# A change to a kernel

A Trainium2 kernel in Tile. Each change is traced through the code before it is run; then its result is given, and at the end why.

## The inputs

From the reference program:

~~~python
D_MODEL = 1024
BATCH = 1
SEQ = 256
DEPTH = 2
GRID_W = 64
CTX_LEN = 256
EPS = 1e-6
ROPE_BASE = 10000.0
ATTN_BLOCK = 128
A_HEADS = 4
A_DK = 128
A_DV = 128
A_WIDTH = A_HEADS * A_DK
HGRN_CHUNK = 16
B_HEADS = 4
B_HALF = 64
B_DV = 2 * B_HALF
B_WIDTH = B_HEADS * B_DV
EVEN_IN = 5 * A_WIDTH + 3 * B_WIDTH
C_HEADS = 16
C_KV_HEADS = 4
C_HEAD_DIM = 64
C_WINDOW = 128
ODD_IN = (C_HEADS + 2 * C_KV_HEADS) * C_HEAD_DIM
N_EXPERTS = 16
N_GROUPS = 4
EXPERTS_PER_GROUP = N_EXPERTS // N_GROUPS
TOP_K = 2
D_EXPERT = 1024
MOE_BLOCK = 128
N_EVEN = (DEPTH + 1) // 2
N_ODD = DEPTH // 2
F32 = jnp.float32
DEPTH_2 = 1
F_GROUP_W = 128
F_WIDTH = D_MODEL // 2
F_GROUPS = F_WIDTH // F_GROUP_W
D_INNER = (3 * D_MODEL) // 2
SSD_HEAD_DIM = 64
SSD_HEADS = D_INNER // SSD_HEAD_DIM
SSD_GROUPS = 4
D_STATE = 128
CONV_W = 3
CHUNK = 128
CONV_CH = D_INNER + 2 * SSD_GROUPS * D_STATE
N_BRANCH = 2
P_IN = F_WIDTH + D_INNER + CONV_CH + 2 * SSD_HEADS + N_BRANCH * D_MODEL
EC_FACTOR = 2
def setup_inputs(seed=0):
    out = dict(first_inputs(seed))
    for name, value in second_inputs(seed + 1).items():
        if name != "x":
            out[name + "_2"] = value
    return out
def setup_inputs(seed=0):
    import zlib
    import numpy as np
    out = dict(_drawn_inputs(seed))
    spreads = {}
    factors = {'hgrn_lb_logits': 3.872,
     'hgrn_onorm_g': 3.215,
     'swa_sink': 8.0,
     'norm_ffn_post_2': 4.029,
     'd_skip_2': 2.953}
    for name, (base, spread) in spreads.items():
        noise = np.random.default_rng([zlib.crc32(name.encode()), seed]).standard_normal(out[name].shape)
        drawn = base * np.exp(spread * noise) if base else spread * noise
        out[name] = __import__('jax').numpy.asarray(drawn.astype(out[name].dtype))
    for name, factor in factors.items():
        out[name] = (out[name] * factor).astype(out[name].dtype)
    return out
~~~

## The kernel

This version passes the check below. Parts that the changes do not touch are left out, as marked.

~~~python
import math
from contextlib import ExitStack
import concourse.bass as bass
import concourse.tile as tile
from concourse import mybir
F = mybir.dt.float32
FR = mybir.dt.float32r
BF = mybir.dt.bfloat16
I32 = mybir.dt.int32
U8 = mybir.dt.uint8
AF = mybir.ActivationFunctionType
OP = mybir.AluOpType
AX = mybir.AxisListType
D = 1024
KT = 8
# ... lines 16 to 18 left out
        self.off, self.n, self.parts = {}, 0, []
    def add(self, name, a):
        a = a.reshape(128, -1)
        self.off[name] = (self.n, a.shape[1])
        self.n += a.shape[1]
        self.parts.append(a)
    def array(self):
        import numpy as np
        return np.ascontiguousarray(np.concatenate(self.parts, axis=1).astype(np.float32, copy=False))
# ... lines 28 to 145 left out
def drive(g):
    while True:
        try:
            next(g)
        except StopIteration as e:
            return e.value
class Weights:
    def __init__(self, tiles, per):
        self.tiles, self.per = tiles, per
    def __call__(self, k, i, j):
        return self.tiles[k // self.per][:, k % self.per, i:j]
class Ahead:
    def __init__(self, k, W, seq):
        self.k, self.W, self.seq, self.w, self.next = k, W, list(seq), {}, None
    def prepare(self):
        self.next = None
# ... lines 162 to 168 stand in the diff
            self.seq.pop(0)
        if self.next is None:
            self.prepare()
        p = self.k.proj3s(self.next, h, n)
        self.seq.pop(0)
        self.prepare()
        return p
class K:
    def __init__(self, tc, A, poff, coff, probe, stop):
# ... lines 178 to 184 stand in the diff
        return self.par[:, o:o + n]
    def C(self, name):
        if name == "ones":
            return self.ones
        for part, off in self.coff.items():
            if name in off:
                o, n = off[name]
                return self.cons[part][:, o:o + n]
    def load_const(self, part, tile, eng=None):
        n = sum(w for _, w in self.coff[part].values())
        (eng or self.nc.scalar).dma_start(tile[:, :n], self.A[part])
        self.cons[part] = tile
    def ps(self, n=512, name="ps"):
        t = self.psum.tile([128, 512], F, name="ps")
        return t[:, :n] if n != 512 else t
    def phase(self, n4, n3, n2, nw=0, keep=False):
        self.end_phase(keep)
        self.nphase += 1
        pool = lambda on, w, n, side: on.enter_context(
            self.tc.tile_pool(name=f"work{w}_{self.nphase}", bufs=n, side=side))
# ... lines 205 to 210 left out
        self.nring = nw
        if nw:
            self.nw = RING - 1
            self.extra = ExitStack()
            self.ring2 = pool(self.extra, 2048, nw, "right")
    def ring2_end(self):
        if self.nring:
            self.extra.close()
        self.nring = 0
    def end_phase(self, keep=False):
# ... lines 221 to 232 left out
    def u4(self, name="u4"):
        return self.big[1024].tile([128, 1024], F, tag="u4", name=name)
    def u3(self, name="u3"):
        return self.big[768].tile([128, 768], F, tag="u3", name=name)
    def u2(self, name="u2"):
        return self.big[512].tile([128, 512], F, tag="u2", name=name)
    def x4(self, name="x"):
        return self.xp.tile([128, 1024], F, tag="x", name=name)
    def sm(self, n, dt=F, name="sm"):
        w = 32 if n <= 32 else 64 if n <= 64 else 128
        return self.smalls[w].tile([128, n], dt, tag=f"s{w}", name=name)
    def keep(self, n, name, dt=F):
        return self.const.tile([128, n], dt, name=name)
    def mm(self, out, lhsT, rhs, start, stop):
        self.nc.tensor.matmul(out, lhsT, rhs, start=start, stop=stop)
    def tr(self, out, in_):
        self.nc.tensor.transpose(out, in_, self.C("id"))
    def copy(self, out, in_, eng=None):
        if eng is None:
            self.flip ^= 1
            eng = "v" if self.flip else "s"
        if eng == "v":
            self.nc.vector.tensor_copy(out, in_)
        else:
            self.nc.scalar.activation(out, in_, AF.Copy)
    def ts(self, out, a, s1, s2=None, op0=OP.mult, op1=None):
        if s2 is None:
            self.nc.vector.tensor_scalar(out, a, s1, None, op0=op0)
        else:
            self.nc.vector.tensor_scalar(out, a, s1, s2, op0=op0, op1=op1 or OP.add)
    def tt(self, out, a, b, op):
        self.nc.vector.tensor_tensor(out, a, b, op=op)
    def mul(self, out, a, b):
        self.tt(out, a, b, OP.mult)
    def add(self, out, a, b):
        self.tt(out, a, b, OP.add)
    def stt(self, out, a, s, b, op0, op1):
        self.nc.vector.scalar_tensor_tensor(out, a, s, b, op0=op0, op1=op1)
    def act(self, out, in_, f, **kw):
        self.nc.scalar.activation(out, in_, f, **kw)
    def wtile(self, k, n):
# ... lines 274 to 287 stand in the diff
    def wrows(self, src, r0=0, n=1024):
        tiles = []
        for j in range(n // 256):
            t = self.wtile(2, 1024)
            self.nc.sync.dma_start(t, src[r0 + 256 * j:r0 + 256 * j + 256].rearrange("(k p) n -> p k n", p=128))
            tiles.append(t)
        return Weights(tiles, 2)
# ... lines 295 to 301 stand in the diff
        self.ts(h, x, -0.5)
        i = self.sm(n, I32, name="rs_i")
        self.nc.vector.tensor_scalar(i, x.bitcast(I32), 1, None, op0=OP.logical_shift_right)
# ... lines 305 to 310 stand in the diff
            y2 = self.sm(n, name="rs_y")
            self.stt(y2, t, 1.5, y, OP.add, OP.mult)
            y = y2
        return y
    def rows(self, cols, nb, out_ps):
        for b in range(nb):
            self.tr(out_ps[:, b * 128:(b + 1) * 128], cols[:, b:b + 1].to_broadcast([128, 128]))
    def square(self, acc, views, j, nt, scale=None):
        s = self.u2(name="sq")
        n = 0
        for i, t in enumerate(views):
            o = s[:, n:n + t.shape[-1]]
            if scale is not None:
                self.act(o, t, AF.Square, scale=scale)
# ... lines 325 to 329 left out
        for b in range(n // 128):
            self.nc.tensor.matmul(acc[32 * b:32 * b + 32, 0:128], self.C("ones")[:, 0:32],
                                  s[:, b * 128:(b + 1) * 128], start=(j == 0), stop=(j == nt - 1),
                                  tile_position=(0, 32 * b))
    def sums(self, acc, nb):
        sb = self.sm(128, name="ssum")
        self.copy(sb[0:32 * nb], acc[0:32 * nb, 0:128])
        ms = self.ps(nb)
        self.mm(ms, sb[0:32 * nb], self.C("grp")[0:32 * nb, 0:nb], True, True)
        return ms
    def rms(self, *a):
        return drive(self.rms_steps(*a))
    def rms_steps(self, cols, width, acc=None):
        n = sum(t.shape[-1] for t in cols[0])
        if acc is None:
            acc = self.ps(128)
# ... lines 346 to 348 left out
        ms = self.sums(acc, n // 128)
# ... lines 350 to 352 left out
        rp = self.ps(n)
# ... lines 354 to 360 left out
        self.act(t, c, AF.Exp, scale=-1.0)
        self.ts(t, t, 1.0, op0=OP.add)
# ... lines 363 to 366 left out
        for _ in self.gemv_steps(*a):
# ... lines 368 to 392 left out
    def stat(self, nparts, rw=None, A=None, S=None, tile=None):
        st = {"n": nparts, "acc": self.ps(128)}
        if rw is not None:
            st.update(A=A, tok=[tile() for _ in range(2 * nparts)])
            ra = self.u2("rwA").rearrange("p (i k e) -> p i k e", i=2, k=KT)
            for i in range(nparts):
                self.mul(ra[:, i], rw, A[:, :, i:i + 1].to_broadcast([128, KT, 32]))
            p = self.ps(2)
            for kt in range(KT):
                self.mm(p[0:32], rw[:, kt, :], S[:, kt, :], kt == 0, kt == KT - 1)
            c = self.sm(2)
            self.copy(c[0:32], p[0:32], "v")
            p = self.ps(32)
            for i in range(nparts):
                self.mm(p[:, 16 * i:16 * i + 16], c[0:32, i:i + 1].to_broadcast([32, 128]), self.C("id")[0:32, 0:16],
                        True, True)
            cb = self.keep(32, "cb")
            self.copy(cb[:, :16 * nparts], p[:, :16 * nparts], "v")
            st.update(ra=ra, c=cb, raw=self.ps(256 * nparts))
        return st
    def stat_add(self, st, views, m):
        self.square(st["acc"], views, m, KT)
        if "raw" in st:
            g = 32 * (m % 4)
            for q, v in enumerate(views):
                self.nc.tensor.matmul(st["raw"][g:g + 32, 256 * q:256 * q + 256], st["ra"][:, q, m, :], v,
                                      start=(m < 4 and q == 0), stop=(m >= 4), tile_position=(0, g),
                                      skip_group_check=True)
            k = m % 4
            if k == 0:
                st["tp"] = [self.ps() for _ in st["tok"]]
            for q, v in enumerate(views):
                xa = self.u2("xa")[:, :256]
                self.act(xa, v, AF.Copy, scale=st["A"][:, m, q:q + 1])
                for b in range(2):
                    self.tr(st["tp"][2 * q + b][:, k * 128:k * 128 + 128], xa[:, b * 128:(b + 1) * 128])
# ... lines 429 to 441 stand in the diff
        self.copy(lt[:, :128 * nb], st["raw"], "s")
        p = self.ps(16 * nb)
        for b in range(nb):
            self.mm(p[:, b * 16:(b + 1) * 16], lt[:, b * 128:(b + 1) * 128], self.C("stk"), True, True)
        lg = self.sm(16 * nb, name="lg")
        l3 = lg.rearrange("p (b n) -> p b n", n=16)
        self.mul(l3, p.rearrange("p (b n) -> p b n", n=16), r.unsqueeze(2).to_broadcast([128, nb, 16]))
        l4 = lg.rearrange("p (q b n) -> p q b n", b=2, n=16)
        for q in range(st["n"]):
            self.add(l4[:, q], l4[:, q], st["c"][:, 16 * q:16 * q + 16].unsqueeze(1).to_broadcast([128, 2, 16]))
        return kr, lg
    def shift_rows(self, S, i):
        t = self.u4("srow")
        for j in range(2):
            p = self.ps()
            for k in range(4):
                self.tr(p[:, k * 128:(k + 1) * 128], S[:, 4 * j + k, i:i + 1].to_broadcast([128, 128]))
            self.copy(t[:, j * 512:(j + 1) * 512], p)
        return t
    def normmod(self, parts, A, S, rp=None):
        if rp is None:
            rp = self.rms(list(zip(*[X for X, _ in parts])), D)
# ... lines 464 to 466 left out
        for j in range(0, KT, per):
# ... lines 468 to 475 left out
    def first_norm(self, parts, cs, mod):
        acc = self.ps(128)
# ... lines 478 to 482 left out
        rp = self.ps()
# ... lines 484 to 489 left out
        for half in range(2):
# ... lines 491 to 511 left out
        return bass.AP(tensor=t.tensor, offset=t.offset + off, ap=[list(t.ap[0])] + [list(d) for d in dims])
# ... lines 513 to 531 left out
    def weave(self, *streams):
        live = [s if isinstance(s, tuple) else (s, 1) for s in streams]
        cond = {}
        while live:
            moved = False
            for s, n in list(live):
                for _ in range(n):
                    if cond.get(s) is not None and not cond[s]():
                        break
                    moved = True
                    try:
                        cond[s] = next(s)
                    except StopIteration:
                        live.remove((s, n))
                        break
            assert moved
    def even(self, hT, fill):
        W = self.A["even_w_in"][0]
# ... lines 550 to 552 left out
        w, got = {}, set()
# ... lines 554 to 609 left out
        def rotary(name, out, h):
            p = yield from unit(name, h)
            raw = self.u2("raw")
# ... lines 613 to 644 left out
        on = self.keep(1, "on_half")
# ... lines 646 to 669 left out
    def hgrn(self, h, FH, q, v, Y, on, have_v):
        nc = self.nc
        qc = 0.5 / math.sqrt(128.0)
        if True:
# ... lines 674 to 735 left out
            S = {}
# ... lines 737 to 767 left out
        rp = yield from self.rms_steps([[p]], 128)
        self.stt(y, y, g, rp, OP.mult, OP.mult)
    def rope_apply(self, out, raw, n=256):
        pr = self.ps(256)
        self.mm(pr, self.C("rot"), raw[:, :256], True, True)
        t = self.u2("rt")
        self.mul(t[:, :256], pr, self.C("sin"))
        self.mul(out[:, :256], raw[:, :256], self.C("cos"))
        self.add(out[:, :256], out[:, :256], t[:, :256])
# ... lines 777 to 782 left out
        nc.vector.tensor_reduce(ls, pr, axis=AX.X, op=OP.add)
# ... lines 784 to 794 left out
        mx, sm = self.sm(2), self.sm(2)
# ... lines 796 to 817 left out
        at = self.u2("at")
# ... lines 819 to 825 left out
    def out_proj(self, ws, YT, modT, gm, parts, st):
        n = 256 * len(parts)
        nxt = self.parts(ws[0], 0)
        for m in range(KT):
            p = self.proj3s(nxt, YT, n)
            if m < 7:
                nxt = self.parts(ws[(m + 1) // 4], (m + 1) % 4)
# ... lines 833 to 843 left out
        self.nc.vector.tensor_reduce(m, v, axis=AX.X, op=OP.max)
# ... lines 845 to 848 left out
        self.nc.vector.tensor_reduce(m2, eq, axis=AX.X, op=OP.max)
# ... lines 850 to 854 left out
        self.nc.vector.tensor_reduce(out, t, axis=AX.X, op=OP.add)
    def counts(self, M, nb, l):
# ... lines 857 to 861 left out
        pre = self.keep(n, f"pre{l}").rearrange("p (b n) -> p b n", n=16)
# ... lines 863 to 871 left out
    def route_steps(self, p, nb, l, after_counts=None):
# ... lines 873 to 876 left out
        self.act(aff, p, AF.Exp, scale=-1.0)
        self.ts(aff, aff, 1.0, op0=OP.add)
# ... lines 879 to 912 left out
        M = self.sm(n, BF, name="Mb").rearrange("p (b n) -> p b n", n=16)
        self.add(M, oh1, oh2)
        pre, cnt = self.counts(M, nb, l)
# ... lines 916 to 931 left out
    def moe0(self, htok, srow, st, parts, modT):
# ... lines 933 to 949 left out
        def routing():
            res["rt"] = yield from self.route_steps(lg, 4, 0, lanes)
        self.weave(routing(), tokens())
        rt, cnt, rest = res["rt"]
        e, r, wt = rt[:, 0:2], rt[:, 2:4], rt[:, 4:6]
        iota = self.C("iota")
        pt = self.ps(32)
        hits = self.u2("hits").bitcast(BF).rearrange("p (k b n) -> p k b n", k=2, b=4)
        for k in range(2):
            for b in range(4):
                self.ts(hits[:, k, b], iota, r[:, k, b:b + 1], op0=OP.is_equal)
# ... lines 961 to 966 left out
        def gather(x):
            xg = self.u4("xg")
            nc.gpsimd.indirect_dma_start(
                out=xg, out_offset=None, in_=h2d[0:512],
                in_offset=bass.IndirectOffsetOnAxis(ap=idx[:, x:x + 1], axis=0))
            return xg
        xg = [gather(0), gather(1)]
        rest()
# ... lines 975 to 989 stand in the diff
        def silu(x, pg):
            s[x] = self.u4("sg")
            for half, p in enumerate(pg):
                self.act(s[x][:, half * 512:(half + 1) * 512], p, AF.Silu)
        def times(x, pu):
            for half, p in enumerate(pu):
                c = slice(half * 512, (half + 1) * 512)
                self.mul(s[x][:, c], s[x][:, c], p)
# ... lines 998 to 1005 stand in the diff
                silu(x, pg)
                if py:
                    store(x - 1, py)
            def next_x(x=x):
                if x < 15:
# ... lines 1011 to 1017 stand in the diff
                xT = nxt["x"]
                pg = self.product(xT, self.wrows(Wg[x + 1]), {2: lambda: times(x, pu), 5: hidden})
# ... lines 1020 to 1049 stand in the diff
                             OP.mult, OP.add)
                    self.stat_add(st, [X[m + k]], m + k)
                yield None
        return finish
    def overflow(self, l, T, C, rt, cnt, ov, store_h, parts, modT):
        nc, tc, A = self.nc, self.tc, self.A
        nb, NB = T // 128, (T - C + 127) // 128
# ... lines 1057 to 1060 left out
        nc.vector.tensor_reduce(mi, cnt, axis=AX.X, op=OP.max)
        most = nc.values_load(mi[0:1, 0:1], min_val=0, max_val=T)
        with tc.If(most > C):
# ... lines 1064 to 1067 left out
            fd = self.dram.tile([T + 128, 1024], F, name=f"fd{l}")
            for b in range(nb + 1):
                nc.gpsimd.dma_start(fd[b * 128:(b + 1) * 128, :], z)
            otok = self.dram.tile([ns + 1024, 1], I32, name=f"otok{l}")
            ow = self.dram.tile([ns + 1024, 1], F, name=f"ow{l}")
            n = ns // 128 + 8
            pad = self.sm(1)
            self.ts(pad, self.C("lane")[:, 0:1], float(T), op0=OP.add)
# ... lines 1076 to 1080 left out
            tgt, tr = v(self.sm(2 * nb)), v(self.sm(2 * nb))
# ... lines 1082 to 1097 left out
            Wg, Wu, Wd = A["moe_w_gate"][l], A["moe_w_up"][l], A["moe_w_down"][l]
            ix, wx = self.keep(1, f"ix{l}", I32), self.keep(1, f"wx{l}")
            xg, hT = self.u4("xgo"), self.u4("hTo").rearrange("p (k n) -> p k n", k=8)
            xT = self.u4("xTo").rearrange("p (k n) -> p k n", k=8)
            wb = [self.u4("wo") for _ in range(2)]
            pb = [self.ps() for _ in range(4)]
            with tc.For_i(0, 16) as e:
                ne = nc.values_load(ci[0:1, bass.ds(e, 1)], min_val=0, max_val=T)
                for r in range(NB):
                    with tc.If(ne > C + 128 * r):
# ... lines 1108 to 1110 left out
                        nc.gpsimd.indirect_dma_start(out=xg, out_offset=None, in_=h2d,
                                                     in_offset=bass.IndirectOffsetOnAxis(ap=ix, axis=0))
# ... lines 1113 to 1141 left out
        X, i = part
# ... lines 1143 to 1150 left out
    def split(self, w, hi, lo):
        self.act(hi.bitcast(FR), w, AF.Copy)
        self.tt(lo.bitcast(FR), w, hi, OP.subtract)
# ... lines 1154 to 1165 left out
    def parts(self, w, m):
        hi, lo = (self.u4(t).rearrange("p (k n) -> p k n", k=8) for t in ("hi", "lo"))
        for j in range(2):
            self.split(w.tiles[j][:, :, m * 128:(m + 1) * 128], hi[:, 4 * j:4 * j + 4], lo[:, 4 * j:4 * j + 4])
        return hi, lo
    def proj3s(self, hl, h, n):
        hi, lo = hl
        p = self.ps(n)
        for kt in range(KT):
            for j, (a, x) in enumerate(((hi, h[0]), (hi, h[1]), (lo, h[0]))):
                self.mm(p, a[:, kt, :].bitcast(FR), x[kt][:, :n], kt == 0 and j == 0, kt == KT - 1 and j == 2)
        return p
    def rows_product(self, src, nk, x):
        acc = [self.ps() for _ in range(4)]
        for k in range(nk):
# ... lines 1181 to 1185 left out
            for m in range(8):
                c = slice(m * 128, (m + 1) * 128)
                o = acc[m // 2][:, (m % 2) * 256:(m % 2) * 256 + 256]
                for j, (a, b) in enumerate(((hi, h[0]), (hi, h[1]), (lo, h[0]))):
                    self.nc.tensor.matmul(o, a[:, c].bitcast(FR), b, start=(k == 0 and j == 0 and m % 2 == 0),
                                          stop=(k == nk - 1 and j == 2), skip_group_check=True)
            yield None
        return [acc[m // 2][:, (m % 2) * 256:(m % 2) * 256 + 256] for m in range(8)]
    def t8(self, x):
        hi, lo = (self.u4(n).rearrange("p (k n) -> p k n", k=8) for n in ("xh", "xl"))
        for j in range(2):
            p = self.ps()
            for k in range(4):
                self.tr(p[:, k * 128:(k + 1) * 128], x[:, (4 * j + k) * 128:(4 * j + k + 1) * 128])
            f = lambda t: t[:, 4 * j:4 * j + 4, :].rearrange("p k n -> p (k n)")
            self.split(p, f(hi), f(lo))
        return hi.bitcast(FR), lo.bitcast(FR)
    def product(self, x, w, inside={}):
        p = [self.ps() for _ in range(2)]
        for kt in range(KT):
            hi, lo = self.u4("hi"), self.u4("lo")
            self.split(w(kt, 0, 1024), hi, lo)
            if kt in inside:
                inside[kt]()
            for j, (s, m) in enumerate(((x[0], hi), (x[0], lo), (x[1], hi))):
                for half in range(2):
                    self.mm(p[half], s[:, kt, :], m[:, half * 512:(half + 1) * 512].bitcast(FR),
                            kt == 0 and j == 0, kt == KT - 1 and j == 2)
        return p
    def odd(self, hp, context, fill):
        nc, A = self.nc, self.A
        W = A["odd_w_qkv"][0]
        sk = self.P("sink")
# ... lines 1219 to 1226 stand in the diff
            for m in range(2):
                p = U.take(hp, 512)
                if m == 1:
                    w = U.w[1024]
                raws.append(self.u2("raw"))
                self.copy(raws[m], p, "s")
                yield None
            wv = [[self.u4(n).rearrange("p (k n) -> p k n", k=4) for _ in range(2)] for n in ("wvh", "wvl")]
            for j in range(2):
                self.split(w.tiles[j][:, :, 256:512], wv[0][j], wv[1][j])
            for b in range(4):
                p = self.ps(256)
                for kt in range(KT):
                    for j, (x, u) in enumerate(((0, 0), (0, 1), (1, 0))):
                        self.mm(p, hp[x][kt][:, b * 128:(b + 1) * 128], wv[u][kt // 4][:, kt % 4, :].bitcast(FR),
                                kt == 0 and j == 0, kt == KT - 1 and j == 2)
                if b % 2 == 0:
                    t = self.u2("vo").rearrange("p (b n) -> p b n", b=2)
# ... lines 1245 to 1251 stand in the diff
            if j % 2 == 0:
                q2[0] = self.u2("qo").rearrange("p (k n) -> p k n", k=2)
            q[j] = q2[0][:, j % 2, :]
            self.copy(q[j], p, "s")
            made.append(j)
        def other():
# ... lines 1258 to 1268 stand in the diff
                yield None
                for j in range(2):
                    p = self.ps()
                    self.mm(p, self.C("dup")[:, j * 128:(j + 1) * 128], raws[m], True, True)
                    k = self.u2("kd")
# ... lines 1274 to 1284 stand in the diff
            for j in range(8):
                yield lambda: j in got and len(v) == 4 and len(kd) == 4
                h = 2 * j + i
# ... lines 1288 to 1293 left out
                nc.vector.tensor_reduce(mx, s, axis=AX.X, op=OP.max)
# ... lines 1295 to 1297 left out
                self.act(Pm, s, AF.Exp, scale=0.125, bias=mx, accum_out=sm[:, 0:1])
# ... lines 1299 to 1306 left out
                for n in range(4):
                    self.tr(pt[:, n * 128:(n + 1) * 128], Pm[:, n * 128:(n + 1) * 128])
# ... lines 1309 to 1336 left out
    def experts(self, htok, shift, onehot, onehotw, G, Wg, Wu, Wd, fill):
        S, n = 128 // G, 1024 // G
        nj = n // 128
        acc = [self.ps() for _ in range(4)]
        xT, s = {}, {}
        def group(g):
            oh = onehot(g)
            xT[g] = self.u4("xTs").rearrange("p (k n) -> p k n", k=8)
            for j in range(2):
                p = self.ps()
                for k in range(4):
                    kt = 4 * j + k
# ... lines 1349 to 1366 left out
        def down(hT, w):
            py = self.ps(n)
# ... lines 1369 to 1376 left out
        def weights(x):
            ow = onehotw(x)
            p = self.ps(256)
            for b in range(2):
                self.tr(p[:, b * 128:(b + 1) * 128], ow[:, b * 128:(b + 1) * 128])
            t = self.u2("owT")
            self.copy(t[:, :256], p)
            return t
        silu(0, first(0, self.wrows(Wg[0])))
        last = None
        for x in range(16):
# ... lines 1388 to 1403 left out
            owT = weights(x)
            fill(x)
            last = down(hT, self.wrows(Wd[x])), owT
# ... lines 1407 to 1411 left out
    def moe1(self, st, shift, part, modT, fill):
        X = part[0]
# ... lines 1414 to 1418 left out
        e, r, wt = rt[:, 0:2], rt[:, 2:4], rt[:, 4:6]
        ov = self.keep(4, "ov1").rearrange("p (k b) -> p k b", k=2)
        self.ts(ov, r, 63.5, op0=OP.is_gt)
        pos = self.keep(4, "pos1").rearrange("p (k b) -> p k b", k=2)
        self.stt(pos, e, 64.0, r, OP.mult, OP.add)
        self.stt(pos, ov, -4096.0, pos, OP.mult, OP.add)
        slot = self.C("slot")
# ... lines 1426 to 1457 left out
        acc = self.experts(htok, shift, onehot, onehotw, 2, A["moe_w_gate"][1], A["moe_w_up"][1],
# ... lines 1459 to 1486 left out
        self.act(u, p, AF.Identity, scale=self.cw[:, 1, ch:ch + 1], bias=self.cb[:, ch:ch + 1])
# ... lines 1488 to 1512 left out
        for kt in range(KT):
# ... lines 1514 to 1523 left out
        self.ts(z, e, 2.0, op0=OP.add)
# ... lines 1525 to 1535 left out
        self.ts(v, v, 0.0, op0=OP.max)
# ... lines 1537 to 1576 left out
    def ctx2_steps(self, mod2):
        self.ssd_params()
        self.Hc = {}
        X = []
# ... lines 1581 to 1590 left out
        blk = lambda c0, n: [(c0, n * 128, m) for m in range(n)]
        U = Ahead(self, self.A["w_in_2"][0], blk(3584, 4) + sum((blk(2048 + 384 * g, 3) for g in range(4)), []))
# ... lines 1593 to 1609 left out
        W = A["w_in_2"][0]
        got, y, fb, tg = {}, [None] * 4, [], []
        blk = lambda c0, n: [(c0, n * 128, m) for m in range(n)]
        grp = lambda g: blk(2048 + 384 * g, 3) + blk(512 + 384 * g, 3)
        U = Ahead(self, W, blk(3584, 4) + blk(4096, 4) + grp(0) + grp(1) + blk(0, 4) + [None] + blk(4656, 4) +
                  blk(4656 + 512, 4) + grp(2) + grp(3) + blk(4656 + 1024, 4) + blk(4656 + 1536, 4))
# ... lines 1616 to 1707 left out
        parts = {}
# ... lines 1709 to 1720 left out
        rp = self.rms([[t] for t in y[0] + y[1] + y[2] + y[3]], 1536)
        for m in range(8):
            self.stt(tg[m], tg[m], 1.0, rp, OP.add, OP.mult)
        ps = drive(prod)
# ... lines 1725 to 1730 left out
        ps = drive(self.rows_product(A["w_out_2"][0], 8, merged))
        mix = []
        acc = self.ps(128)
# ... lines 1734 to 1765 left out
    def scan_group(self, g, got):
# ... lines 1767 to 1779 left out
        for d in range(2):
# ... lines 1781 to 1783 left out
            for h0 in (0, 3):
# ... lines 1785 to 1797 left out
                for b in range(2):
                    for j in range(3):
# ... lines 1800 to 1803 left out
                        nc.tensor.matmul(pd[pr // 2][64 * i:64 * i + 64, c:c + 128],
                                         xd[:, b, hl * 64:hl * 64 + 64], E[:, b, j],
                                         start=first[bank], stop=(d == 1), tile_position=(0, 64 * i),
                                         skip_group_check=True)
# ... lines 1808 to 1837 left out
    def post(self, X, mix, g, modT, gm, name, acc=None, st=None):
        rp = self.rms([[t] for t in mix], D, acc)
# ... lines 1840 to 1847 left out
    def moe2(self, st, shift):
# ... lines 1849 to 1852 left out
        nc.vector.tensor_reduce(mx, n3(p), axis=AX.X, op=OP.max)
# ... lines 1854 to 1857 left out
        nc.vector.tensor_reduce(s, aff, axis=AX.X, op=OP.add)
# ... lines 1859 to 1862 left out
            self.nc.tensor.transpose(pa[0:16, b * 128:(b + 1) * 128], aff[:, b, :], self.C("id"))
        at, wk = self.u2("eat")[0:16, 0:256], self.u2("ewk")[0:16, 0:256]
        self.copy(at, pa[0:16], "v")
        self.copy(wk, pa[0:16], "v")
        for _ in range(4):
# ... lines 1868 to 1875 left out
        M = self.sm(32, BF, name="Mb").rearrange("p (b n) -> p b n", n=16)
# ... lines 1877 to 1879 left out
        pre, _ = self.counts(M, 2, 2)
        self.ts(pre, pre, 64.0, op0=OP.add)
# ... lines 1882 to 1884 left out
        slot = self.C("slot32")
# ... lines 1886 to 1902 left out
    def run(self, stack):
        tc, nc, A = self.tc, self.nc, self.A
        pool = lambda n, b, **k: stack.enter_context(tc.tile_pool(name=n, bufs=b, **k))
        self.const = pool("const", 1)
        self.smalls = {w: pool(f"small{w}", b) for w, b in ((32, 24), (64, 10), (128, 4))}
        self.ring = pool("ring", RING)
        self.xp = pool("xp", 4)
        self.psum = pool("psum", 8, space=bass.MemoryType.PSUM)
        self.dram = pool("dram", 1, space=bass.MemoryType.DRAM)
# ... lines 1912 to 1914 left out
        parts = self.load_x()
# ... lines 1916 to 1924 left out
        if self.stop in ("mix2", "fin2"):
# ... lines 1926 to 1934 left out
            X = parts[0][0]
            return self.run2(X, mod2, self.normmod([(X, 0)], self.coef(mod2, self.P("norm_mix_pre"), 1, "a5"),
                                                   mod2[:, 0:8, :]))
        if self.stop in ("odd", "moe1"):
            self.gemv(A["ada_w"][1], cs, self.P("adab1"), mod1, range(12))
            return self.run1(parts)
        hT = self.first_norm(parts, cs, mod0)
        def fill(got):
            yield lambda: ("q", 3) in got
            yield from self.gemv_steps(A["ada_w"][0], cs, self.P("adab0"), mod0, range(4, 12))
            yield from self.gemv_steps(A["ada_w"][1], cs, self.P("adab1"), mod1, range(12))
        YT = self.even(hT, fill)
        ws = [self.wcols(A["even_w_out"][0], c) for c in (0, 512)]
        parts = self.load_x()
        a1, s1 = self.coef(mod0, self.P("nffn0"), 4, "a1"), mod0[:, 24:32, :]
        st = self.stat(2, self.router_w(A["router_w"]), a1, s1, self.u4)
# ... lines 1951 to 1959 left out
        finish = self.moe0(st["tok"], srow, st, parts, mod0)
        if self.stop == "moe0":
# ... lines 1962 to 1968 stand in the diff
        nc.sync.dma_start(t[:, 0:896], A["msk"])
        self.load_const("rope", self.u4("crope"), nc.sync)
        yield None
# ... lines 1972 to 1983 left out
        nc.vector.tensor_copy(self.idb, self.C("id"))
        self.bandb = self.keep(512, "bandb", BF).rearrange("p (b n) -> p b n", b=2)
        nc.vector.tensor_copy(self.bandb, self.C("band").rearrange("p (b n) -> p b n", b=2))
    def dump(self, parts):
# ... lines 1988 to 2019 stand in the diff
                yield None
        drive(part(0))
        hp = [[t[:, k].bitcast(FR) for t in x for k in range(2)] for x in h]
        YT = self.odd(hp, part(1), self.gemv_steps(A["w_mod_2"][0], cs2, self.P("adab2"), mod2, range(12)))
        ws = [self.wcols(A["odd_w_out"][0], c) for c in (0, 512)]
        one = parts[0:1]
        a3, s3 = self.coef(mod1, self.P("nffn1"), 4, "a3"), mod1[:, 24:32, :]
        st = self.stat(1, self.router_w(A["router_w"]), a3, s3, self.x4)
# ... lines 2028 to 2033 left out
        X = one[0][0]
# ... lines 2035 to 2038 left out
        acc = [self.ps(128) for _ in range(2)]
        for m in range(8):
            self.square(acc[0], [X[m]], m, 8)
            self.square(acc[1], [X[m]], m, 8, fng[:, m:m + 1])
        r1 = self.rsqrt(self.sums(acc[0], 2), 2, 1.0 / D)
        ms = self.sm(2)
        self.mul(ms, r1, r1)
        self.tt(ms, ms, self.sums(acc[1], 2), OP.mult)
        r2 = self.rsqrt(ms, 2, 1.0 / D)
        self.mul(r2, r2, r1)
        rp = self.ps()
# ... lines 2050 to 2059 left out
    def state_pool(self):
        self.end_phase()
        self.states = ExitStack()
        self.hp = self.states.enter_context(self.tc.tile_pool(name="states", bufs=4))
    def run2(self, X, mod2, hT):
        tc, nc, A = self.tc, self.nc, self.A
        one = [(X, 0)]
        mix, acc = self.mixer2(hT)
        a6, s6 = self.coef(mod2, self.P("norm_ffn_pre"), 4, "a6"), mod2[:, 24:32, :]
        st = self.stat(1, self.router_w(A["w_router_2"][0]), a6, s6, self.x4)
# ... lines 2070 to 2080 left out
        acc = self.moe2(st, s6)
# ... lines 2082 to 2091 left out
    def load_x(self):
        parts = []
        for q in range(2):
            X = []
            for j in range(0, KT, 4):
                t = self.x4("x").rearrange("p (k n) -> p k n", k=4)
                self.nc.sync.dma_start(t, self.A["xT"][j * 128:(j + 4) * 128, 256 * q:256 * q + 256]
                                       .rearrange("(k p) n -> p k n", p=128))
                X += [t[:, k, :] for k in range(4)]
            parts.append((X, q))
        return parts
def layouts(inp):
# ... lines 2104 to 2108 left out
    a["xT"] = np.ascontiguousarray(np.concatenate([np.asarray(inp["x"])[0], np.asarray(inp["ctx"])[0]], axis=0).T)
# ... lines 2110 to 2112 left out
    return a, p.off, {part: q.off for part, q in c.items()}
WEIGHTS = ["ada_w", "even_w_in", "even_w_out", "odd_w_qkv", "odd_w_out", "router_w", "moe_w_gate",
           "moe_w_up", "moe_w_down", "w_mod_2", "w_in_2", "w_fourier_2", "w_ssd_out_2", "w_out_2",
# ... lines 2116 to 2121 stand in the diff
def body(tc, A, poff, coff, probe=None, stop=None):
    k = K(tc, A, poff, coff, probe, stop)
    with ExitStack() as stack:
        k.run(stack)
        k.end_states()
def kernel(**inputs):
    import numpy as _np
    import concourse.bacc as _bacc
    from concourse import mybir as _mybir
    from concourse.bass_utils import run_bass_kernel_spmd as _run
# ... lines 2132 to 2137 left out
    A["out"] = nc.dram_tensor("out_0_dram", (1024, 256), F, kind="ExternalOutput").ap()
# ... lines 2139 to 2141 left out
    got = r.results[0]["out_0_dram"]
    return _np.ascontiguousarray(got.T)[None]
~~~

## The check

Each version is built for the chip and then run in the instruction-level simulator with its race detector on. The run must end, and the outputs must be finite and agree with the reference within bounds. A version can fail by a data race, a semaphore race, a deadlock, NaN or inf, wrong values, a read of memory that it has not written, or a refusal by the build. The simulator fills memory that was never written with NaN and refuses most reads of bytes that still belong to an earlier tile. Tile gives a tile its slot at its first write; tiles of one tag take their slots in the order in which the code first writes them, while other ready work may be reordered; a deadlock over slots is found when the kernel is built. The race detector takes semaphore waits and drains, with what follows from them, as order. Queue order serves between TensorE's matmuls and transposes, except in the row-tile case below; on another engine it does not order a compute instruction's write after an earlier compute instruction's read, whatever the distance. It also counts as data races, when nothing orders them, two engines on one PSUM bank and 32-partition quadrant, reads included; two matmuls from different row tiles of one tiling mode into one bank and quadrant; and two Pool instructions in which different Q7 cores both read or both write the same 16 partitions, the cores being counted from each operand's start partition. A wait on an engine's compute instruction covers its earlier compute instructions. Most reads of SBUF or PSUM bytes last written under another tensor's name are refused, padding included.

## Change 1, to the kernel above

~~~diff
--- before.py
+++ after.py
@@ -162,7 +162,7 @@
         if self.seq and self.seq[0]:
             c0, n, m = self.seq[0]
             if c0 not in self.w:
-                self.w = {c0: self.k.wcols(self.W, c0, n)}
+                self.w[c0] = self.k.wcols(self.W, c0, n)
             self.next = self.k.parts(self.w[c0], m)
     def take(self, h, n):
         while self.seq[0] is None:
@@ -178,7 +178,7 @@
         self.tc, self.nc, self.A = tc, tc.nc, A
         self.poff, self.coff = poff, coff
         self.probe, self.stop = probe, stop
-        self.nw = self.nring = self.late = 0
+        self.nw = self.nring = 0
         self.flip, self.work, self.right, self.states, self.nphase = 0, None, None, None, 0
     def P(self, name, shape=None):
         o, n = self.poff[name]
@@ -274,14 +274,11 @@
         self.nw = (self.nw + 1) % (RING + self.nring)
         pool = self.ring if self.nw < RING else self.ring2
         return pool.tile([128, k, n], F, tag="w", name="w")
-    def wqueue(self):
-        self.late -= 1
-        return self.nc.gpsimd if self.late >= 0 else self.nc.sync
     def wcols(self, src, c0, n=512):
         tiles = []
         for j in range(2):
             t = self.wtile(4, 512)
-            self.wqueue().dma_start(t[:, :, :n],
+            self.nc.sync.dma_start(t[:, :, :n],
                                    src[j * 512:(j + 1) * 512, c0:c0 + n].rearrange("(k p) n -> p k n", p=128))
             tiles.append(t)
         return Weights(tiles, 4)
@@ -295,7 +292,9 @@
     def put(self, name, ap):
         if self.probe and name in self.probe:
             self.nc.gpsimd.dma_start(self.probe[name], ap)
-    def rsqrt(self, ms, n, pre=1.0):
+    def rsqrt(self, *a):
+        return drive(self.rsqrt_steps(*a))
+    def rsqrt_steps(self, ms, n, pre=1.0):
         x = self.sm(n, name="rs_x")
         self.ts(x, ms, pre, 1e-6, OP.mult, OP.add)
         h = self.sm(n, name="rs_h")
@@ -305,6 +304,7 @@
         y = self.sm(n, name="rs_y")
         self.nc.vector.tensor_scalar(y.bitcast(I32), i, -1.0, 1597463007.0, op0=OP.mult, op1=OP.add)
         for _ in range(3):
+            yield None
             t = self.sm(n, name="rs_t")
             self.mul(t, y, y)
             self.mul(t, t, h)
@@ -429,13 +429,16 @@
             if k == 3:
                 for t, p in zip(st["tok"], st["tp"]):
                     self.copy(t[:, (m - 3) * 128:(m + 1) * 128], p)
+    def stat_steps(self, st):
+        nb = 2 * st["n"]
+        ms = self.sums(st["acc"], nb)
+        yield None
+        r = yield from self.rsqrt_steps(ms, nb, 1.0 / D)
+        st["rp"] = self.ps(128 * nb)
+        self.rows(r, nb, st["rp"])
     def stat_end(self, st):
         nb = 2 * st["n"]
         r = self.rsqrt(self.sums(st["acc"], nb), nb, 1.0 / D)
-        if "raw" not in st:
-            rp = self.ps(128 * nb)
-            self.rows(r, nb, rp)
-            return rp
         kr = self.keep(nb, "rtok")
         self.copy(kr, r, "v")
         lt = self.u2("lt")
@@ -975,15 +978,17 @@
         ov = self.keep(8, "ov0").rearrange("p (k b) -> p k b", k=2)
         self.ts(ov, r, 127.5, op0=OP.is_gt)
         self.overflow(0, 512, 128, rt, cnt, ov, lambda: h2d, parts, modT)
-        pos, nov = (self.sm(8).rearrange("p (k b) -> p k b", k=2) for _ in range(2))
+        last = 15 * 128
+        pos = self.keep(8, "pos0").rearrange("p (k b) -> p k b", k=2)
         self.stt(pos, e, 128.0, r, OP.mult, OP.add)
-        self.ts(nov, ov, -1.0, 1.0, OP.mult, OP.add)
-        self.mul(pos, pos, nov)
+        self.stt(pos, ov, 4096.0, pos, OP.mult, OP.add)
         posi = self.keep(8, "posi", I32).rearrange("p (k b) -> p k b", k=2)
-        self.copy(posi, pos, "v")
-        wm = self.keep(8, "wm0").rearrange("p (k b) -> p k b", k=2)
-        self.mul(wm, wt, nov)
-        yd = self.dram.tile([2048, 1024], F, name="yd")
+        self.ts(posi, pos, float(last), op0=OP.min)
+        self.ts(pos, pos, float(-last), op0=OP.add)
+        yd = self.dram.tile([last + 1, 1024], F, name="yd")
+        z = self.u4("z")
+        nc.vector.memset(z[0:1], 0.0)
+        nc.gpsimd.dma_start(yd[last:last + 1], z[0:1])
         Wg, Wu, Wd = A["moe_w_gate"][0], A["moe_w_up"][0], A["moe_w_down"][0]
         xT = self.t8(xg[0])
         s, pg = {}, self.product(xT, self.wrows(Wg[0]))
@@ -998,8 +1003,28 @@
         def store(x, py):
             y = self.u4("y")
             for half, p in enumerate(py):
-                self.copy(y[:, half * 512:(half + 1) * 512], p, "s")
-            nc.gpsimd.dma_start(yd[x * 128:(x + 1) * 128, :], y)
+                self.copy(y[:, half * 512:(half + 1) * 512], p, None if x == 15 else "s")
+            if x < 15:
+                nc.gpsimd.dma_start(yd[x * 128:(x + 1) * 128, :], y)
+            return y
+        ys, ow = {}, []
+        def collect():
+            for b in range(4):
+                for k in range(2):
+                    t = ys[b, k] = self.u4("yk")
+                    nc.gpsimd.indirect_dma_start(
+                        out=t, out_offset=None, in_=yd,
+                        in_offset=bass.IndirectOffsetOnAxis(ap=posi[:, k, b:b + 1], axis=0))
+        def weights():
+            p = self.ps()
+            for b in range(4):
+                o, u = self.sm(128), self.sm(128)
+                self.ts(o, iota, pos[:, 0, b:b + 1], wt[:, 0, b:b + 1], OP.is_equal, OP.mult)
+                self.ts(u, iota, pos[:, 1, b:b + 1], wt[:, 1, b:b + 1], OP.is_equal, OP.mult)
+                self.add(o, o, u)
+                self.tr(p[:, b * 128:(b + 1) * 128], o)
+            ow.append(self.u2("owT"))
+            self.copy(ow[0], p, "s")
         py, nxt = None, {}
         for x in range(16):
             def flush(x=x, pg=pg, py=py):
@@ -1011,7 +1036,7 @@
                     nxt["x"] = self.t8(xg[1])
                     if x < 14:
                         xg[1] = gather(x + 2)
-            pu = self.product(xT, self.wrows(Wu[x]), {2: flush, 5: next_x})
+            pu = self.product(xT, self.wrows(Wu[x]), {2: flush, 5: collect if x == 15 else next_x})
             def hidden(x=x):
                 nxt["h"] = self.t8(s.pop(x))
             if x < 15:
@@ -1020,30 +1045,27 @@
             else:
                 times(x, pu)
                 hidden()
-            py = self.product(nxt["h"], self.wrows(Wd[x]))
-        store(15, py)
-        self.late = 7
-        self.ring2_end()
-        ys = {}
-        for b in range(4):
-            w = self.wtile(2, 1024)
-            for k in range(2):
-                t = ys[b, k] = w[:, k]
-                nc.gpsimd.indirect_dma_start(
-                    out=t, out_offset=None, in_=yd,
-                    in_offset=bass.IndirectOffsetOnAxis(ap=posi[:, k, b:b + 1], axis=0))
+            py = self.product(nxt["h"], self.wrows(Wd[x]), {5: weights} if x == 14 else {})
+        y15 = store(15, py)
         def finish(q, st):
             X, i = parts[q]
+            c = slice(256 * q, 256 * q + 256)
+            ps = [self.ps() for _ in range(4)]
+            for m in range(KT):
+                self.nc.tensor.matmul(ps[m // 2][:, m % 2 * 256:m % 2 * 256 + 256], y15[:, m * 128:(m + 1) * 128],
+                                      ow[0][:, c], start=(m % 2 == 0), stop=False, skip_group_check=True)
+            yield None
             for b in (2 * q, 2 * q + 1):
-                self.act(ys[b, 0], ys[b, 0], AF.Copy, scale=wm[:, 0, b:b + 1])
-                self.stt(ys[b, 0], ys[b, 1], wm[:, 1, b:b + 1], ys[b, 0], OP.mult, OP.add)
+                self.act(ys[b, 0], ys[b, 0], AF.Copy, scale=wt[:, 0, b:b + 1])
+                self.stt(ys[b, 0], ys[b, 1], wt[:, 1, b:b + 1], ys[b, 0], OP.mult, OP.add)
                 yield None
             for m in range(0, KT, 2):
-                p = self.ps()
+                p = ps[m // 2]
                 for k in range(2):
                     for b in range(2):
-                        c = 256 * k + 128 * b
-                        self.tr(p[:, c:c + 128], ys[2 * q + b, 0][:, (m + k) * 128:(m + k + 1) * 128])
+                        self.nc.tensor.matmul(p[:, 256 * k + 128 * b:256 * k + 128 * b + 128],
+                                              ys[2 * q + b, 0][:, (m + k) * 128:(m + k + 1) * 128], self.C("id"),
+                                              start=False, stop=True, skip_group_check=True)
                 yield None
                 for k in range(2):
                     self.stt(X[m + k], p[:, 256 * k:256 * k + 256], modT[:, 40 + m + k, i:i + 1], X[m + k],
@@ -1219,8 +1241,8 @@
         kd, v, q, Y, po, got, raws, made, q2 = [], [], {}, {}, {}, set(), [], [], [None]
         def project():
             blk = lambda c0, n: [(c0, 512, m) for m in range(n)]
-            U = Ahead(self, W, blk(0, 4) + blk(1024, 2) + [None] + blk(512, 4))
-            for j in range(4):
+            U = Ahead(self, W, blk(0, FIRST) + blk(1024, 2) + [None] + blk(0, 4)[FIRST:] + blk(512, 4))
+            for j in range(FIRST):
                 query(j, U.take(hp, 256))
                 yield None
             yield lambda: "ctx" in got
@@ -1245,7 +1267,7 @@
                 self.copy(t[:, b % 2, :], p, "s")
                 v.append(t[:, b % 2, :])
                 yield None
-            for j in range(4, 8):
+            for j in range(FIRST, 8):
                 query(j, U.take(hp, 256))
                 yield None
         def query(j, p):
@@ -1258,11 +1280,13 @@
             yield from context
             got.add("ctx")
         def rotate():
-            for j in range(4):
-                yield lambda: j in made
-                self.rope_apply(q[j], q[j])
-                got.add(j)
-                yield None
+            def queries(js):
+                for j in js:
+                    yield lambda: j in made
+                    self.rope_apply(q[j], q[j])
+                    got.add(j)
+                    yield None
+            yield from queries(range(FIRST))
             for m in range(2):
                 yield lambda: len(raws) > m
                 self.rope_apply(raws[m], raws[m])
@@ -1274,11 +1298,7 @@
                     self.copy(k, p)
                     kd.append(k)
                     yield None
-            for j in range(4, 8):
-                yield lambda: j in made
-                self.rope_apply(q[j], q[j])
-                got.add(j)
-                yield None
+            yield from queries(range(FIRST, 8))
         def attend(i, b):
             r = slice(64 * i, 64 * i + 64)
             c = slice(b * 128, (b + 1) * 128)
@@ -1962,7 +1982,11 @@
             for q in range(2):
                 drive(finish(q, self.stat(1)))
             return self.dump(parts)
-        self.run1(parts, finish)
+        st = [self.stat(1) for _ in range(2)]
+        drive(finish(0, st[0]))
+        self.weave(finish(1, st[1]), self.stat_steps(st[0]))
+        drive(self.stat_steps(st[1]))
+        self.run1(parts, [t["rp"] for t in st])
     def late_consts(self):
         nc, A = self.nc, self.A
         t = self.u4("cmask")
@@ -1988,32 +2012,26 @@
         for q, (X, i) in enumerate(parts):
             for m in range(8):
                 self.nc.gpsimd.dma_start(self.probe["x"][m][:, 256 * q:256 * q + 256], X[m])
-    def run1(self, parts, finish=None):
+    def run1(self, parts, rp=None):
         tc, nc, A = self.tc, self.nc, self.A
         self.phase(*PHASES["odd"])
         self.load_const("rope", self.u4("crope"))
         mod1 = self.mod1
         cs2 = self.silu_c("c2T")
         mod2 = self.keep(96, "mod2").rearrange("p (k i) -> p k i", i=2)
+        if rp is None:
+            rp = [self.rms([[t] for t in X], D) for X, _ in parts]
         A2 = self.coef(mod1, self.P("nmix1"), 1, "a2")
         h = [[self.u4(n).rearrange("p (k n) -> p k n", k=2) for _ in range(4)] for n in ("hh", "hl")]
         def part(q):
             X, i = parts[q]
-            st = self.stat(1)
-            if finish:
-                yield from finish(q, st)
-            else:
-                for m in range(KT):
-                    self.stat_add(st, [X[m]], m)
-            rp = self.stat_end(st)
-            yield None
             c = slice(256 * q, 256 * q + 256)
             for j in range(0, KT, 2):
                 t = self.u2("hn").rearrange("p (k n) -> p k n", k=2)
                 for k in range(2):
                     m = j + k
                     b = mod1[:, m, i:i + 1]
-                    self.stt(t[:, k], X[m], A2[:, m, i:i + 1], rp, OP.mult, OP.mult)
+                    self.stt(t[:, k], X[m], A2[:, m, i:i + 1], rp[q], OP.mult, OP.mult)
                     self.act(h[0][j // 2][:, k, c].bitcast(FR), t[:, k], AF.Identity, bias=b)
                     self.stt(h[1][j // 2][:, k, c].bitcast(FR), t[:, k], b, h[0][j // 2][:, k, c], OP.add,
                              OP.subtract)
@@ -2116,6 +2134,7 @@
            "w_router_2", "w_e_gate_2", "w_e_up_2", "w_e_down_2"]
 RING = 7
 PACE = (1, 2)
+FIRST = 2
 FILL = (3, 5, 10, 2)
 PHASES = {"even": (20, 0, 11), "moe0": (20, 0, 3, 2), "odd": (15, 0, 21), "moe1": (3, 0, 9, 7), "mix2": (13, 10, 4),
           "moe2": (2, 0, 11, 9)}
~~~

### Trace

1. The diff, hunk by hunk:
 - `Ahead.prepare`: `self.w` keeps its old entries. Touches tag `w`.
 - `late` and `wqueue` go; `wcols` loads on sync.
 - `rsqrt` becomes a driver of `rsqrt_steps`. Tag s32.
 - `stat_steps` is added and the branch without `raw` leaves `stat_end`. PSUM.
 - `moe0` setup: keep tile `pos0`, `posi` clamped at 1920, `yd` with 1921 rows, a zero row.
 - `store` keeps expert 15 on chip; `collect` gathers 8 u4 tiles; `weights` builds `owT` (u2) through s128 tiles and one bank.
 - Loop: `collect` at x=15, `weights` at x=14; `ring2_end()` goes.
 - `finish`: four banks accumulate `y15` and then the gathered rows.
 - `odd`: queries are split at `FIRST`=2.
 - `run`/`run1`: `finish` runs before the odd phase; `rp` is passed in.

2. Are the row indices right? For expert e and slot r, `pos = 128e + r`, plus 4096 when `ov`. `posi = min(pos, 1920)`. e=0, r=0 gives 0; e=7, r=5 gives 901; e=14, r=127 gives 1919; e=15, r=3 gives 1923, clamped to 1920; an overflow gives at least 4096, clamped to 1920. Stores for x=0..14 cover rows 0..1919, and the `z[0:1]` DMA covers row 1920 after its memset. No row is unwritten or out of range. These numbers are exact in fp32, and the int32 output comes from a VectorE op on SBUF.

3. Does `pos - 1920` select only expert 15? For e=15 without overflow it is r in 0..127. For e=14 it is at most -1. An overflow gives at least 2176. `iota` spans 128 columns, as the `hits` reshape shows (1024 bf16 over 8). The product is zero for all but expert 15. `pos` and `wt` are both used as [P,1] scalars; the Trainium skill's VectorE page wants one dtype for two pointer scalars. `pos0` is fp32. The tile behind `wt` is on left-out lines, but `ov`, `e` and `r` come from the same `rt` and serve in fp32 arithmetic.

4. Is an overflowed choice counted twice? `wt` is no longer masked, but its gathered row is the zero row, so it adds 0. The `overflow` call keeps its arguments.

5. Does `collect` run after all stores? At x=15 the `Wu` product calls `flush` at kt=2, which stores `py` of x=14, and `collect` at kt=5. The stores are traced first, and the DRAM tile `yd` carries the write-to-read dependencies as semaphores.

6. Orientation of the expert 15 term: `o` is [token, slot]; its transpose fills `owT` as [slot, 512 tokens], all columns written. `lhsT = y15[:, 128m:128m+128]` is [slot, d] and rhs `ow[0][:, 256q:256q+256]` is [slot, token], so the output is [d, token], which matches X. Empty slots meet zero weights but must be finite: `idx` construction is left out, and the gather reads real rows of `h2d[0:512]`, which keeps y15 finite.

7. Accumulation flags. For bank m//2: m=0 has start=True, which clears the whole bank's bits and writes columns 0..255; m=1 has start=False on cleared bits, so it overwrites columns 256..511. The later matmuls against `id` have start=False on set bits, so they add. The PSUM page of the Trainium skill states exactly this for a bank with one `first_mm`. m=6 and 7 follow the same pattern in bank 3. The `acc` matmuls of `square` lie in another bank.

8. PSUM count. `finish(0)`: four banks plus acc0, five. In the weave: four for `finish(1)`, acc0, acc1, ms0, rp0, at most eight, with acc0 freed once `sums` copied it. `finish(0)`'s banks are released by reads traced earlier. Then ms1 and rp1 join rp0 with acc1. At x=14, pg 2, py 2 and the `weights` bank make five. In the odd phase rp0 goes in `part(0)`, and rp1 holds one bank until `part(1)`, whose steps need no new bank. The psum pool outlives the phase, so rp stays readable. `stt` takes `rp[q]` as its only PSUM tensor.

9. u4 slots at x=15, 20 in the phase: eight `yk`, xT 2, s 1, a hi/lo pair or two, then xh/xl 2 when xT is dead, then y. That is about 15 plus any constants held there. u2 has three: `owT` held, two left for `sq`, each released after its own matmuls. `hits` is read earlier. s128 has four slots: `o` and `u` per b, released by the add and the transpose in code order. No cycle appears. `z` is short-lived.

10. `ring2_end()` is gone. Does the right-side pool close before the next phase? `phase` calls `end_phase` first; its body is left out. The moe1 phase opens a seven-slot extra ring, and no printed caller closes that either, so the close lies in the left-out lines. With `nring` still 2 until then, `wtile` picks an open pool.

11. Sequence in `project`: takes at (0,0), (0,1), then prepare loads 1024; after the take of (1024,1) the next entry is None, and `U.w[1024]` exists when m==1 reads it, since prepare loads nothing at the None. The next take pops None and finds c0=0 in `w`, using m=2, 3, then 512 loads. For the other users of `Ahead`, the starts 3584, 4096, 2048+384g, 512+384g, 0 and 4656+512i are all distinct, so no stale hit arises.

12. Ring slots in that stretch, seven: w[0] two, w[1024] two, leaving three for the woven gemv stream. A column block of two tiles fits (six). A prefetch of two blocks would need eight and could block; the `gemv_steps` body is left out, so it stays an open doubt.

13. `rotate` waits: j=0,1 need `made`; then raws, kd, then j=2..7. `attend` waits for j in `got` and four of v and kd. The query conditions depend only on `project`, which waits only for "ctx", so the weave always moves. `raws` and `kd` in u2 do not grow; fewer q tiles are live early.

14. `rsqrt_steps` yields between rounds; h and y are separate s32 tiles among 24, and dependencies are tracked by tile. The printed calls pass arguments by position, as `*a` needs.

15. Forecast: no fault follows from the printed lines. The riskiest new access is the gather from `yd` at x=15, closed by the store of x=14 at kt=2 and the zero row at 1920. The residual risk is a slot deadlock in the ring from the retained w[0]. A pass is expected.

Verdict before the run: it passes the check (chance of passing: 77 in 100).

### Result

The version passed the check.

## Why change 1 passed

A near version deadlocked:

~~~text
DeadlockException: Deadlock detected!
Tile rw_20614 (needed by I-20615, InstMemset from kernel.py::842) is waiting for a slot of tag 'rw' (without tag= or offset=, a tile's tag is its name) of pool 'const' (bufs=1); all of that tag's slots are held by rw_12694.
Tile wvh_10724 (needed by I-10757, InstActivation from kernel.py::272) is waiting for a slot of tag 'u4' of pool 'work1024_3' (bufs=15); all of that tag's slots are held by crope_10652, hh_10664, hh_10665, hh_10666, hh_10667, hi_10711, hi_10717, hl_10668, hl_10669, hl_10670, hl_10671, lo_10712, lo_10718, wvh_10723, wvl_10725.
[cut]
~~~

From that version to this one (the hunks that bear on the fault; 4 others are left out):

~~~diff
--- before.py
+++ after.py
@@ -1242,33 +1242,31 @@
         def project():
             blk = lambda c0, n: [(c0, 512, m) for m in range(n)]
-            w = self.wcols(W, 1024)
-            wk = [self.parts(w, m) for m in range(2)]
+            U = Ahead(self, W, blk(0, FIRST) + blk(1024, 2) + [None] + blk(0, 4)[FIRST:] + blk(512, 4))
+            for j in range(FIRST):
+                query(j, U.take(hp, 256))
+                yield None
+            yield lambda: "ctx" in got
+            for m in range(2):
+                p = U.take(hp, 512)
+                if m == 1:
+                    w = U.w[1024]
+                raws.append(self.u2("raw"))
+                self.copy(raws[m], p, "s")
+                yield None
             wv = [[self.u4(n).rearrange("p (k n) -> p k n", k=4) for _ in range(2)] for n in ("wvh", "wvl")]
-            for m in range(2):
-                raws.append(self.u2("raw"))
-            U = Ahead(self, W, blk(0, 4) + blk(512, 4))
-            for i in range(2):
-                h = [[t[:, 256 * i:256 * i + 256] for t in x] for x in hp]
-                if i:
-                    yield lambda: "ctx" in got
-                for m in range(2):
-                    p = self.proj3s(wk[m], h, 256)
-                    self.copy(raws[m][:, 256 * i:256 * i + 256], p, "s")
-                    if m == 0 and i == 0:
-                        for j in range(2):
-                            self.split(w.tiles[j][:, :, 256:512], wv[0][j], wv[1][j])
-                    made.append(("k", m, i))
-                    yield None
-                t = self.u2("vo").rearrange("p (b n) -> p b n", b=2)
-                for b in range(2):
-                    p = self.ps(256)
-                    for kt in range(KT):
-                        for j, (x, u) in enumerate(((0, 0), (0, 1), (1, 0))):
-                            self.mm(p, h[x][kt][:, b * 128:(b + 1) * 128], wv[u][kt // 4][:, kt % 4, :].bitcast(FR),
-                                    kt == 0 and j == 0, kt == KT - 1 and j == 2)
-                    self.copy(t[:, b, :], p, "s")
-                    v.append(t[:, b, :])
-                    yield None
-            for j in range(8):
+            for j in range(2):
+                self.split(w.tiles[j][:, :, 256:512], wv[0][j], wv[1][j])
+            for b in range(4):
+                p = self.ps(256)
+                for kt in range(KT):
+                    for j, (x, u) in enumerate(((0, 0), (0, 1), (1, 0))):
+                        self.mm(p, hp[x][kt][:, b * 128:(b + 1) * 128], wv[u][kt // 4][:, kt % 4, :].bitcast(FR),
+                                kt == 0 and j == 0, kt == KT - 1 and j == 2)
+                if b % 2 == 0:
+                    t = self.u2("vo").rearrange("p (b n) -> p b n", b=2)
+                self.copy(t[:, b % 2, :], p, "s")
+                v.append(t[:, b % 2, :])
+                yield None
+            for j in range(FIRST, 8):
                 query(j, U.take(hp, 256))
                 yield None
~~~

The odd phase is the tight place: `"odd": (15, 0, 21)` gives tag `u4` 15 slots. `crope` takes one and the `hh`/`hl` tiles eight, so six remain. The four `wvh`/`wvl` tiles leave two, room for one `hi`/`lo` pair.

Here `p = U.take(hp, 512)` uses each K-weight pair once, over all 512 columns, before `wv` is written. Both K pairs can then be released: 9 + 4 = 13, and one query pair makes 15. `[None]` also delays the next pair until after the V products are traced.

The near version built both pairs with `wk = [self.parts(w, m) for m in range(2)]` and used each again at `i=1`, behind `yield lambda: "ctx" in got` and after the V products of `i=0`. That needs 9 + 4 + 4 = 17. The message shows 15 holders: `crope`, eight `hh`/`hl`, two `hi`, two `lo`, `wvh_10723` and `wvl_10725`, with `wvh_10724` waiting. Those V products need every `wv` tile, while the pairs are released only by later K products. That closing of the cycle is likely, as the message does not print it; the `rw` wait is likely downstream.

The rule is in the code's counts and the message: a slot is free only after its tile's last use.

On a chip. No chip run of this version is shown, and a pass in the simulator leaves that open.

The trace in hindsight. The forecast was right, but the tightest count was not made. Step 9 counts `u4` only for the 20-slot phase at x=15. Step 13 covers `u2` and the generators' conditions, and step 11 notes the `None` entry without tying it to slots; none counts the odd phase's 15 `u4` slots. The decision rested on the absence of a fault. Step 3's "at least 2176" is a loose bound: an overflow has r of at least 128, so the least value is 4224 - 1920 = 2304. Steps 3, 6, 10 and 12 rested partly on left-out lines. The pass settles for this build the ring doubt of steps 12 and 15 and the pool close of step 10.

To carry over. When a change reorders projections or builds split weights ahead in a phase with few slots, add the long-lived tiles of that tag to every pair whose last use is traced after the next tiles' consumers, and compare the sum with the phase's count.
